# A change to a kernel

A Trainium2 kernel in raw Bass. Each change is traced through the code before it is run; then its result is given, and at the end why.

## The inputs

From the reference program:

~~~python
D_MODEL = 1024
BATCH = 1
SEQ = 128
DEPTH = 2
DEC_BATCH = 1
DEC_SEQ = 512
PAST_LEN = 128
GRID_W = 64
N_EVEN = (DEPTH + 1) // 2
N_ODD = DEPTH // 2
EPS = 1e-6
Q_BLOCK = 128
ROPE_BASE = 10000.0
B_HEADS = 8
B_KV_HEADS = 2
B_HEAD_DIM = 64
A_HEADS = 4
A_QK_DIM = 64
A_V_DIM = 128
A_CHUNK = 64
EVEN_IN = B_HEADS * B_HEAD_DIM + 2 * B_KV_HEADS * B_HEAD_DIM + A_HEADS * (2 * A_QK_DIM + 2 * A_V_DIM) + 4 * A_HEADS
EVEN_MIX = B_HEADS * B_HEAD_DIM + A_HEADS * A_V_DIM
C_HEADS = 8
C_Q_LORA = 384
C_KV_LORA = 256
C_NOPE = 64
C_ROPE = 32
C_V = 64
D_RNN = 512
RG_BLOCKS = 8
RG_BW = D_RNN // RG_BLOCKS
RG_C = 8.0
CONV_W = 4
CONV_LEFT = 2
ODD_IN = C_Q_LORA + C_KV_LORA + C_ROPE + 2 * D_RNN
ODD_MIX = C_HEADS * C_V + D_RNN
N_EXPERTS = 16
EXPERT_FF = 512
EC_CAPACITY = 2
kernel_name = 'hybrid_diffusion_prefix_step'
~~~

The reference program's inputs, by name, type and shape:

~~~text
x_prompt: float32 [1, 128, 1024]
x_sample: float32 [1, 512, 1024]
state_mlstm_C: float32 [1, 1, 2, 4, 64, 128]
state_mlstm_n: float32 [1, 1, 2, 4, 64]
state_mlstm_m: float32 [1, 1, 2, 4]
cache_gqa_k: float32 [1, 1, 128, 2, 64]
cache_gqa_v: float32 [1, 1, 128, 2, 64]
cache_mla_ckv: float32 [1, 1, 128, 256]
cache_mla_krope: float32 [1, 1, 128, 32]
state_rglru_h: float32 [1, 1, 2, 512]
c: float32 [1, 1024]
c_ctx: float32 [1024]
norm1_w: float32 [2, 1024]
norm2_w: float32 [2, 1024]
final_norm_w: float32 [1024]
ada_w: float32 [2, 1024, 6144]
ada_b: float32 [2, 6144]
ev_w_in: float32 [1, 1024, 2320]
ev_w_out: float32 [1, 1024, 1024]
gqa_q_norm: float32 [1, 64]
gqa_k_norm: float32 [1, 64]
mlstm_gate_b: float32 [1, 16]
mlstm_norm_w: float32 [1, 512]
od_w_in: float32 [1, 1024, 1696]
od_w_out: float32 [1, 1024, 1024]
mla_q_norm: float32 [1, 384]
mla_kv_norm: float32 [1, 256]
mla_w_uq: float32 [1, 384, 768]
mla_w_ukv: float32 [1, 256, 1024]
rg_conv_w: float32 [1, 4, 512]
rg_conv_b: float32 [1, 512]
rg_wa: float32 [1, 2, 8, 64, 64]
rg_ba: float32 [1, 2, 512]
rg_wx: float32 [1, 2, 8, 64, 64]
rg_bx: float32 [1, 2, 512]
rg_lambda: float32 [1, 2, 512]
router_w: float32 [2, 1024, 16]
exp_w_gate: float32 [2, 16, 1024, 512]
exp_w_up: float32 [2, 16, 1024, 512]
exp_w_down: float32 [2, 16, 512, 1024]
~~~

## The kernel

This version passes the check below. Parts that the changes do not touch are left out, as marked.

~~~python
import itertools
import math
from contextlib import ExitStack
import concourse.bass as bass
from concourse import mybir
F32 = mybir.dt.float32
F32R = mybir.dt.float32r
U32 = mybir.dt.uint32
I32 = mybir.dt.int32
BF16 = mybir.dt.bfloat16
ALU = mybir.AluOpType
ACT = mybir.ActivationFunctionType
AX = mybir.AxisListType
P = 128
D = 1024
KD = D // P
NS, NP = 512, 128
NT = NS + NP
TILES = NT // P
ST = NS // P
PT = ST
EPS = 1e-6
BH, BKV, BD = 8, 2, 64
AH, AQ, AV = 4, 64, 128
# ... lines 25 to 32 left out
CH, CQL, CKVL, CNOPE, CROPE, CV = 8, 384, 256, 64, 32, 64
CQK = CNOPE + CROPE
# ... lines 35 to 41 left out
class Steps:
    def __init__(self, eng, sem):
        self.eng, self.sem, self.n = eng, sem, 0
    def __call__(self, ins):
        self.n += 1
        ins.then_inc(self.sem, 1)
        return self.n
    def wait(self):
        self.eng.wait_ge(self.sem, self.n)
    def link(self, ins):
        self(ins)
        self.wait()
class Carve:
    def __init__(self, ap, at=0):
        self.ap, self.at = ap, at
    def __call__(self, *dims):
        n = 1
        for d in dims:
            n *= d
        assert self.at + n <= self.ap.shape[1], (self.at, n, self.ap.shape)
        a = self.ap[:, self.at:self.at + n]
        self.at += n
        if len(dims) == 1:
            return a
        names = "abcde"[:len(dims)]
        spec = "p (" + " ".join(names) + ") -> p " + " ".join(names)
        return a.rearrange(spec, **{k: v for k, v in zip(names[1:], dims[1:])})
def build(nc, A, O):
    ctx = ExitStack()
    with ctx:
# ... lines 72 to 86 left out
        def dram(name, shape):
            return nc.dram_tensor(name, shape, F32, kind="Internal").ap()
        x_rows = dram("x_rows", [NT, D])
        xm_rows = dram("xm_rows", [NT, D])
        mod_rows = dram("mod_rows", [2, 2, 6 * D])
        ring = sb("ring", [P, 6, 4096])
        xT = sb("xT", [P, KD, NT])
        xr = sb("xr", [P, TILES, D])
# ... lines 95 to 97 left out
        hold = sb("hold", [P, 2, D])
        psum = ctx.enter_context(nc.psum_tensor("psum", [P, 8, 512], F32))
# ... lines 100 to 102 left out
        ringf = ring[:, :, :].rearrange("p a b -> p (a b)")
        projf = proj[:, :, :].rearrange("p a b -> p (a b)")
        ring_r, xT_r, xr_r = rounded("ring", 6 * 4096), rounded("xT", KD * NT), rounded("xr", TILES * D)
# ... lines 106 to 124 left out
        def load_bias(sp, c, loaded):
            l, j = CHUNKS[c]
            for g in range(GRP):
                at = j * 2048 + g * 512
                sp.dma_start(modrow[32 * g:32 * g + 2, c % 2, :], A["ada_b"][l:l + 1, at:at + 512].to_broadcast([2, 512])).then_inc(loaded, 16)
        def chunk_rows(dve, own, c, banks):
            for g in range(GRP):
                q = slice(32 * g, 32 * g + 2)
                own(dve.tensor_tensor(modrow[q, c % 2, :], psum[q, banks[c % 2], :], modrow[q, c % 2, :], ALU.add))
            own.wait()
        def store_chunk(sp, c, stored):
            l, j = CHUNKS[c]
            for g in range(GRP):
                at = j * 2048 + g * 512
                sp.dma_start(mod_rows[l, :, at:at + 512], modrow[32 * g:32 * g + 2, c % 2, :]).then_inc(stored, 16)
# ... lines 140 to 142 left out
        xTl = xr_r.rearrange("p (t k c) -> p t k c", t=TILES, k=KD)
        GR = 52
        def cube(x, at, n):
            return x[:, at:at + KD * n].rearrange("p (k n) -> p k n", k=KD)
        def front_weight(i):
            c, n = FRONT_CUTS[i]
            raw_at = 2 * (i % 2) * 4096
            return cube(ringf, raw_at, n), cube(ring_r, raw_at + 4096, n), cube(ring_r, raw_at, n), A["ev_w_in"][0, :, c:c + n].rearrange("(k p) n -> p k n", p=P)
        R4 = Carve(ringf, 4 * 4096)
        gates = R4(8, P)
        g_f, g_i, g_b, g_a, g_m, g_w1, g_en, g_wk = (gates[:, i, :] for i in range(8))
        rhs = R4(2, 5)
        S8 = R4(5)
        mn8 = R4(1)
        mp52, nme, tmp5, tmp10, decw = R4(1), R4(1), R4(5), R4(10), R4(10)
        ZEROED = slice(4 * 4096, R4.at)
        nm_r = ring_r[:, R4.at:R4.at + P]
        R4(P)
# ... lines 161 to 166 stand in the diff
        XM = Carve(xm[:, :, :].rearrange("p a b -> p (a b)"))
        tabs, wqk, kc = XM(ST, 2, BD), XM(2, BD), XM(P)
        cols, dec = XM(4, GR), XM(2, 10)
        gtab = XM(8 + 5 + 10 + GR + GR)
        onehot_dh, onehot_step, onehot_dt, pick_raw, spread = (gtab[:, a:b] for a, b in ((0, 8), (8, 13), (13, 23), (23, 75), (75, 127)))
        selpair = XM(2, P)
# ... lines 173 to 179 stand in the diff
        carry = R2(2, 2, AV + 1)
        carryp = R2(2, 2, AV + 1)
        masks = R2(2, P)
        num_w = R2(512)
        identb = nc.alloc_sbuf_tensor_at("ml_ident", [P, P], BF16, offset=place["ring"] + 4 * R2.at)
        maskb = nc.alloc_sbuf_tensor_at("ml_masks", [P, 2, P], BF16, offset=place["ring"] + 4 * (R2.at + 64))
        assert R2.at + 64 + 128 <= 4 * 4096
        def col(kind, d, t, h=0, n=1):
            at = 32 * d + AH * t + h
            return cols[:, kind, at:at + n]
        def values_of(t, lo=0, n=AH):
            return proj[:, t, C_VA + 129 * lo:C_VA + 129 * (lo + n)].rearrange("p (h e) -> p h e", e=AV + 1)
        def front():
            s = {n: sem("f0_" + n) for n in ("consts", "cin", "silu", "fixed", "ada", "row_act", "row_dve", "modT", "modcol", "recip", "diag", "tmp", "tmpa", "xhigh",
                                             "gb", "ssq", "root", "own", "mown", "turned", "mm", "act", "dve",
                                             "used", "rows", "stored0", "stored1", "bias0", "bias1", "xlow", "whigh", "wlow", "zero", "m0", "tabs", "late", "ones",
                                             "gT", "gL", "gB", "rhs", "e8", "S", "mp", "gM", "gE", "decw", "cT", "cols", "pick", "bits",
                                             "sq", "hsum", "hroot", "normed", "kcache", "rot", "roped", "group", "g_act", "g_dve", "half", "out", "aown", "down")}
# ... lines 198 to 203 left out
            junk = turned_q.rearrange("p a b -> p (a b)")[:, 0:D]
            diag = roped.rearrange("p a b -> p (a b)")[:, 0:2 * P].rearrange("p (a c) -> p a c", a=2)
# ... lines 206 to 251 left out
            def heads(x):
                return x.rearrange("p (h d) -> p h d", d=BD)
            with nc.Block("front") as block:
                @block.sync
                def _(sp):
# ... lines 257 to 275 left out
                    sp.dma_start(c_rows[0:KD, :], A["c"].rearrange("a (k p) -> (a k) p", p=P)).then_inc(s["consts"], 16)
                    sp.dma_start(c_rows[KD:2 * KD, :], A["c_ctx"].rearrange("(k p) -> k p", p=P)).then_inc(s["consts"], 16)
                    sp.dma_start(c_rows[2 * KD:3 * KD, :], A["norm1_w"][0].rearrange("(k p) -> k p", p=P)).then_inc(s["consts"], 16)
                    sp.dma_start(c_rows[3 * KD:5 * KD, :], A["ada_b"][0, 0:2 * D].rearrange("(k p) -> k p", p=P)).then_inc(s["consts"], 16)
                    sp.dma_start(ident[:, :], A["ident"]).then_inc(s["consts"], 16)
                    for k in range(KD):
                        sp.dma_start(first_buf[k], piece_source(0, k)).then_inc(s_ada[k], 16)
                    for t in range(TILES):
                        sp.dma_start(xr[:, t, :], A["x_sample"][0, t * P:(t + 1) * P, :] if t < ST else A["x_prompt"][0]).then_inc(x_in[t], 16)
                        if t in (0, 4):
                            sp.dma_start(weights[t // 4][0], weights[t // 4][3]).then_inc(w_in[t // 4], 16)
                    sp.dma_start(gate_b, A["mlstm_gate_b"].to_broadcast([P, 16])).then_inc(s["gb"], 16)
                    sp.wait_ge(s["zero"], 1)
                    with nc.allow_non_contiguous_dma(reason="8 words"):
                        sp.dma_start(S8[0:8, 0:1], A["state_mlstm_m"][0, 0].rearrange("d (h e) -> (d h) e", e=1)).then_inc(s["m0"], 16)
# ... lines 291 to 323 left out
                def _(pe):
# ... lines 325 to 342 left out
                    def turn(n):
                        pe.wait_ge(s["diag"], n + 1)
                        if n >= 2:
                            pe.wait_ge(s["tmp"], n - 1)
# ... lines 347 to 351 left out
                        mm.then_inc(s["turned"], 1)
# ... lines 353 to 360 left out
                    def piece(n):
                        c, k = pieces[n]
                        pe.wait_ge(s_p[n % NMOD], 16 * (n // NMOD + 1))
                        if n == 0:
                            pe.wait_ge(s["tmp"], ST)
# ... lines 366 to 436 left out
                def _(act):
# ... lines 438 to 490 left out
                    for what, n in plan:
# ... lines 492 to 498 left out
                        elif what == "apply":
# ... lines 500 to 504 left out
                            for k in range(4, KD):
                                ins = act.activation(xm[:, n % 2, k * P:(k + 1) * P], bank(5 + 2 * (n % 2))[:, (k - 4) * P:(k - 3) * P], ACT.Identity,
                                                     scale=modcol[:, 1, k, c:c + 1], bias=modcol[:, 0, k, c:c + 1])
                            ins.then_inc(s["tmpa"], 1)
                            act.wait_ge(s["tmp"], n + 1)
# ... lines 510 to 517 left out
                        elif what == "norm_a":
                            act.wait_ge(s["act"], act_done(2 * TILES + n))
                            act.wait_ge(s["dve"], dve_done(2 * TILES + n))
                            if n >= 2:
                                act.wait_ge(s["roped"], n - 1)
                            act.activation(roped[:, n % 2, :], proj[:, n, 0:640], ACT.Square).then_inc(s["sq"], 1)
                            act.wait_ge(s["hsum"], n + 1)
                            act.activation(hroot[:, 10 * n:10 * n + 10], hsum[:, 10 * n:10 * n + 10], ACT.Sqrt, scale=1.0 / BD, bias=EPS).then_inc(s["hroot"], 1)
# ... lines 526 to 528 left out
                def _(dve):
                    own = Steps(dve, s["own"])
                    mown = Steps(dve, s["mown"])
                    def apply(t):
                        dve.wait_ge(s["turned"], t + 1)
# ... lines 534 to 538 left out
                        ins.then_inc(s["tmp"], 1)
                        dve.wait_ge(s["xhigh"], t + 1)
                        dve.tensor_tensor(xTl[:, t], xm[:, t % 2, :].rearrange("p (k c) -> p k c", k=KD), xTh[:, :, t * P:(t + 1) * P], ALU.subtract).then_inc(s["xlow"], 1)
# ... lines 542 to 552 left out
                    def weights_low(i):
                        raw, high, low = weights[i][0:3]
                        for k in range(0, KD, 2):
                            dve.wait_ge(s["whigh"], 4 * i + k // 2 + 1)
                            dve.tensor_tensor(low[:, k:k + 2, :], raw[:, k:k + 2, :], high[:, k:k + 2, :], ALU.subtract).then_inc(s["wlow"], 1)
# ... lines 558 to 574 left out
                    def gate(step):
                        both = ((slice(0, 20), P - 1), (slice(32, GR), 0))
                        if step == 1:
                            dve.wait_ge(s["zero"], 1)
# ... lines 579 to 608 left out
                        elif step == 3:
# ... lines 610 to 618 left out
                            dve.wait_ge(s["zero"], 2)
# ... lines 620 to 646 left out
                    def norm_c(t):
# ... lines 648 to 653 left out
                        dve.sem_inc(s["roped"], 1)
                    def group(g):
                        what, t = groups[g]
                        b = 4 + g % 2
                        if what == "kc":
                            dve.wait_ge(s["group"], g + 1)
                            own(dve.tensor_copy(kT[0][0:64, 0:P], psum[0:64, b, 0:P]))
                            dve.tensor_copy(kT[1][64:P, 0:P], psum[64:P, b, 0:P]).then_inc(s["g_dve"], 1)
                        elif what == "kmq":
                            dve.wait_ge(s["group"], g + 1)
                            own(dve.tensor_copy(kT[0][0:64, (t + 1) * P:(t + 2) * P], psum[0:64, b, 0:P]))
                            dve.tensor_copy(kT[1][64:P, (t + 1) * P:(t + 2) * P], psum[64:P, b, 0:P]).then_inc(s["g_dve"], 1)
# ... lines 666 to 668 left out
                    for what, n in plan:
# ... lines 670 to 674 left out
                        elif what == "xs":
                            dve.wait_ge(s["root"], n + 1)
                            dve.reciprocal(rstd[:, n:n + 1], rstd[:, n:n + 1]).then_inc(s["recip"], 1)
                            if n >= 2:
                                dve.wait_ge(s["turned"], n - 1)
# ... lines 680 to 691 left out
                        elif what == "norm_a":
                            dve.wait_ge(s["sq"], n + 1)
                            dve.tensor_reduce(hsum[:, 10 * n:10 * n + 10], heads(roped[:, n % 2, :]), AX.X, ALU.add).then_inc(s["hsum"], 1)
# ... lines 695 to 707 left out
                def _(pool):
                    pool.memset(ringf[:, ZEROED], 0.0).then_inc(s["zero"], 1)
                    pool.memset(nm_r.bitcast(F32), 0.0).then_inc(s["zero"], 1)
# ... lines 711 to 715 left out
                    for t in range(ST):
                        pool.wait_ge(s["normed"], t + 1)
                        if t >= 2:
                            pool.wait_ge(s["roped"], t - 1)
                        x = proj[:, t, 0:640].rearrange("p (h a u i) -> p h a u i", a=2, u=2, i=16)
                        o = turned_q[:, t % 2, :].rearrange("p (h a u i) -> p h a u i", a=2, u=2, i=16)
                        sn = tabs[:, t, 1, :].rearrange("p (a u i) -> p a u i", a=2, u=2)
# ... lines 723 to 740 stand in the diff
            KW = s2(4, AH, AQ)
            QW = s2(2, AH * AQ)
            mq1 = s2(2, 2, NS)
            sq = s2(512)
# ... lines 745 to 759 left out
            with nc.Block("mlstm") as block:
                @block.gpsimd
                def _(pool):
                    for n, (d, i) in enumerate(steps):
                        t = turn_of(d, i)
                        if n >= 2:
                            pool.wait_ge(s["qt"], n - 1)
                        pool.tensor_tensor(QW[:, n % 2, :].rearrange("p (h d) -> p h d", d=AQ), proj[:, t, C_QA:C_QA + AH * AQ].rearrange("p (h d) -> p h d", d=AQ),
# ... lines 768 to 773 stand in the diff
                        d, i = sums[u]
                        t = tile_of(d, i)
                        pe.wait_ge(s["kw"], u + 1)
                        if u >= 4:
# ... lines 778 to 790 left out
                    def bounds(i, d):
# ... lines 792 to 794 left out
                        pe.matmul(bank(2 + d).rearrange("p (i n) -> p i n", i=4), identb[:, :], maskb[:, d, :].unsqueeze(1).to_broadcast([P, 4, P]),
                                  start=True, stop=False, skip_group_check=True)
                        for n in range(4):
                            r, j = n // 2, n % 2
                            mm = pe.matmul(psum[:, 2 + d, n * P:(n + 1) * P], pick[0:64 + GR, 32 * d + AH * t + 2 * j + r:32 * d + AH * t + 2 * j + r + 1].to_broadcast([64 + GR, P]), nm_r[0:64 + GR, :],
# ... lines 800 to 824 left out
                    def turn(n):
                        t = order[n]
                        pe.wait_ge(s["ready"], n + 1)
                        if n >= 4:
                            pe.wait_ge(s["copied"], n - 3)
                        for k in range(4):
                            mm = pe.transpose(bank(n % 4)[:, k * P:(k + 1) * P], HA[:, t, k * P:(k + 1) * P], ident[:, :])
                        mm.then_inc(s["turned"], 1)
# ... lines 833 to 839 left out
                    for i, t in enumerate(order):
# ... lines 841 to 851 left out
                        if i:
                            pe.wait_ge(s["both"], i)
# ... lines 854 to 858 left out
                def _(act):
# ... lines 860 to 875 left out
                    def squares(i):
                        act.wait_ge(s["both"], i + 1)
# ... lines 878 to 889 left out
                    for i in range(TILES):
                        if i + 1 < TILES:
                            exponent(i + 1, 0)
                        if i == TILES - 1:
                            act.wait_ge(s["sq"], i)
                            act.activation(rs[:, 0:4 * i], ssq[:, 0:4 * i], ACT.Sqrt, scale=1.0 / AV, bias=EPS).then_inc(s["root"], 1)
# ... lines 896 to 900 left out
                    act.activation(rs[:, 4 * TILES - 4:4 * TILES], ssq[:, 4 * TILES - 4:4 * TILES], ACT.Sqrt, scale=1.0 / AV, bias=EPS).then_inc(s["last_root"], 1)
                    for n, t in enumerate(order):
                        act.wait_ge(s["turned"], n + 1)
                        act.activation(xT[:, 4:8, t * P:(t + 1) * P], bank(n % 4).rearrange("p (k c) -> p k c", k=4), ACT.Copy).then_inc(s["copied"], 1)
                @block.vector
                def _(dve):
                    own = Steps(dve, s["own"])
                    def weigh_keys(u):
# ... lines 909 to 912 left out
                        dve.tensor_tensor(KW[:, u % 4], proj[:, t, C_KA:C_KA + AH * AQ].rearrange("p (h d) -> p h d", d=AQ),
                                          col(3, d, t, 0, AH).unsqueeze(2).to_broadcast([P, AH, AQ]), ALU.mult).then_inc(s["kw"], 1)
# ... lines 915 to 945 left out
                    def backward(i):
# ... lines 947 to 955 left out
                        ins.then_inc(s["both"], 1)
# ... lines 957 to 962 left out
                    def gated(n):
# ... lines 964 to 968 left out
                        ins.then_inc(s["ready"], 1)
# ... lines 970 to 987 left out
                    dve.wait_ge(s["last_root"], 1)
# ... lines 989 to 991 left out
                def _(sp):
                    sp.wait_ge(s["carry"], len(sums))
                    for d in range(2):
                        for r in range(2):
                            sp.dma_start(O[2][0, 0, d, r::2].rearrange("j d e -> d j e"), carryp[r * 64:r * 64 + 64, d, :, 0:AV]).then_inc(s["h"], 16)
                            with nc.allow_non_contiguous_dma(reason="words"):
                                sp.dma_start(O[3][0, 0, d, r::2].rearrange("j (d e) -> d j e", e=1), carryp[r * 64:r * 64 + 64, d, :, AV:AV + 1]).then_inc(s["h"], 16)
# ... lines 999 to 1005 stand in the diff
            Pb = tmp(NB, NT)
            mx, nb, rsum, rr = (small[:, 300 + 8 * i:300 + 8 * i + NB] for i in range(4))
            units = [(h, t) for h in range(heads) for t in range(TILES)]
            wide = [t < ST for _, t in units]
            N = len(units)
            NSL = len(slots)
            HALF = NT // 2
# ... lines 1013 to 1019 stand in the diff
                return u % TILES == 3
            def wait_rows(eng, u):
                before = (u + TILES - 4) // TILES
                if by_act(u):
                    eng.wait_ge(s["na"], before + 1)
                else:
                    eng.wait_ge(s["n"], u - before + 1)
            with nc.Block(name) as block:
# ... lines 1028 to 1034 stand in the diff
                        h, t = units[u]
                        wait_rows(pe, u)
                        if u >= 1:
                            pe.wait_ge(s["c0"], u)
                        for j in range(TILES if wide[u] else 1):
                            mm = pe.transpose(psum[:, 4 + j // 4, (j % 4) * P:(j % 4 + 1) * P], Pb[:, u % NB, j * P:(j + 1) * P], ident[:, :])
                        mm.then_inc(s["t"], 1)
                    def values(pair):
# ... lines 1043 to 1046 left out
                        for j in range(TILES):
                            for r in range(2):
                                h = 2 * pair + r
                                pe.matmul(psum[64 * r:64 * r + 64, 6, :], v_of(h, 0, j), slots[h % NSL][:, j, :], start=(j == 0), stop=(j == TILES - 1))
                        for r in range(2):
                            h = 2 * pair + r
                            mm = pe.matmul(psum[64 * r:64 * r + 64, 7, 0:P], v_of(h, PT, 0), ctxT[:, h % 4, :], start=True, stop=True)
                        mm.then_inc(s["o"], 1)
                    for i in range(N + NB - 1):
                        if i < N:
                            h, t = units[i]
# ... lines 1058 to 1069 stand in the diff
                            turn(u)
                            if u % (2 * TILES) == 1 and u > 1:
                                values(u // (2 * TILES) - 1)
                    values(heads // 2 - 1)
                @block.vector
                def _(dve):
                    if "vector" in extra:
                        extra["vector"](dve)
                    own = Steps(dve, s["own"])
                    def take(pair):
                        dve.wait_ge(s["o"], pair + 1)
                        dve.tensor_copy(xT[:, pair, 0:NS], psum[:, 6, :]).then_inc(s["out"], 1)
                        dve.tensor_copy(xT[:, pair, NS:NT], psum[:, 7, 0:P]).then_inc(s["out"], 1)
                    for i in range(N + NB - 1):
                        if i < N:
                            dve.wait_ge(s["s"], i + 1)
                            own.link(dve.tensor_reduce(mx[:, i % NB:i % NB + 1], scores(i), AX.XY if wide[i] else AX.X, ALU.max))
                            if i >= NB:
                                dve.wait_ge(s["p"], i - NB + 1)
                            dve.tensor_scalar(nb[:, i % NB:i % NB + 1], mx[:, i % NB:i % NB + 1], -scale, None, ALU.mult).then_inc(s["max"], 1)
# ... lines 1090 to 1095 left out
                        if i >= NB - 1:
# ... lines 1097 to 1101 left out
                            if wide[u]:
                                dve.tensor_copy(slots[h % NSL][:, :, t * P:(t + 1) * P], psum[:, 4:6, :].rearrange("p a (b c) -> p (a b) c", c=P)[:, 0:TILES, :]).then_inc(s["c0"], 1)
# ... lines 1104 to 1111 left out
                def _(act):
                    if "scalar" in extra:
                        extra["scalar"](act)
                    for i in range(N + NB - 1):
                        if i < N:
# ... lines 1117 to 1119 left out
                            act.activation(rows(i), scores(i), ACT.Exp, bias=nb[:, i % NB:i % NB + 1], scale=scale,
                                           accum_out=rsum[:, i % NB:i % NB + 1]).then_inc(s["p"], 1)
                        if 1 <= i <= N and by_act(i - 1):
                            u = i - 1
                            act.wait_ge(s["sum"], u + 1)
                            act.activation(Pb[:, u % NB, :], Pb[:, u % NB, :], ACT.Copy, scale=rr[:, u % NB:u % NB + 1]).then_inc(s["na"], 1)
                @block.gpsimd
                def _(pool):
                    if "gpsimd" in extra:
                        extra["gpsimd"](pool)
                    for u in range(N):
# ... lines 1131 to 1133 left out
                        w = NT if wide[u] else P
                        pool.tensor_scalar(Pb[:, u % NB, 0:w], Pb[:, u % NB, 0:w], rr[:, u % NB:u % NB + 1], None, ALU.mult).then_inc(s["n"], 1)
        idx = sb("idx", [CAP, NE], I32)
        gate = sb("gate", [CAP, NE])
        wv = ringf[:, 0:2 * 4096].rearrange("p (k n) -> p k n", k=KD)
# ... lines 1139 to 1154 stand in the diff
        for e in range(1, NE):
            EXPERT_ORDER += [(0, e), (1, e), (2, e - 1)]
        EXPERT_ORDER.append((2, NE - 1))
        PLACE_OF = {w: m for m, w in enumerate(EXPERT_ORDER)}
        NSLOT, NHIGH, HW = 8, 6, 2048
        SLOT_AT = (4, 5, 2, 3, 0, 1, 6, 7)
        span_of = {n: place[n] for n in ("ring", "xT", "xr")}
        assert span_of["xT"] == span_of["ring"] + 4 * 6 * 4096 and span_of["xr"] == span_of["xT"] + 4 * KD * NT
        wraw = [nc.alloc_sbuf_tensor_at(f"wraw{i}", [P, 4096], F32, offset=place["ring"] + 4 * 4096 * SLOT_AT[i]) for i in range(NSLOT)]
        wlow = [nc.alloc_sbuf_tensor_at(f"wlow{i}", [P, 4096], F32R, offset=place["ring"] + 4 * 4096 * SLOT_AT[i]) for i in range(NSLOT)]
        def load_weights(sp, l, m, ready):
            n, e = EXPERT_ORDER[m]
            src = A[EXPERT_W[n]][l, e].rearrange("(p k) n -> p (k n)", p=P)
            sp.dma_start(wraw[m % NSLOT][:, :], src).then_inc(ready[m % NSLOT], 16)
        def expert_semaphores(l):
            return [sem(f"x{l}_w{i}") for i in range(NSLOT)]
        def out_and_route(l, early, ready):
            s = {n: sem(f"o{l}_{n}") for n in ("mods", "mm", "gx", "x", "sq", "root", "own", "xm", "turned", "copied",
                                              "lg", "mx", "ex", "pt", "pown", "recip", "aff", "affT", "top", "it", "st", "row0", "row1",
                                              "whigh", "wlow", "xhigh", "xlow")}
            cs = Carve(projf)
            mods, nw = cs(2, 2, D), cs(D)
            junk = cs(D)
# ... lines 1178 to 1180 left out
            affT = cs(NT)
# ... lines 1182 to 1189 left out
            with nc.Block(f"out_{l}") as block:
                @block.sync
                def _(sp):
                    for cond in range(2):
                        for j in range(2):
                            sp.dma_start(mods[:, cond, j, :], mod_rows[l, cond:cond + 1, (3 + j) * D:(4 + j) * D].to_broadcast([P, D])).then_inc(s["mods"], 16)
                    sp.dma_start(nw, A["norm2_w"][l:l + 1, :].to_broadcast([P, D])).then_inc(s["mods"], 16)
                    with nc.allow_non_contiguous_dma(reason="64-byte rows"):
                        sp.dma_start(rw, A["router_w"][l].rearrange("(k p) e -> p k e", p=P)).then_inc(s["mods"], 16)
                    for m in range(2):
                        load_weights(sp, l, m, ready)
                    for t in range(TILES):
                        sp.wait_ge(s["x"], 2 * (t + 1))
                        sp.dma_start(x_rows[t * P:(t + 1) * P, :], xr[:, t, :]).then_inc(s["st"], 16)
# ... lines 1204 to 1213 left out
                def _(pe):
# ... lines 1215 to 1229 left out
                    def turn(t):
                        pe.wait_ge(s["xm"], t + 1)
                        for h in range(2):
                            if t >= 1:
                                pe.wait_ge(s["copied"], 2 * (t - 1) + h + 1)
                            for k in range(4):
                                mm = pe.transpose(bank(4 + h)[:, k * P:(k + 1) * P], xm[:, t % 2, (4 * h + k) * P:(4 * h + k + 1) * P], ident[:, :])
                            mm.then_inc(s["turned"], 1)
                    def logits(t):
                        pe.wait_ge(s["copied"], 2 * t + 2)
# ... lines 1240 to 1269 left out
                def _(dve):
                    own = Steps(dve, s["own"])
                    def residual(t, h):
                        u = 2 * t + h
                        dve.wait_ge(s["mm"], u + 1)
                        dve.tensor_tensor(g, bank(u % 4), hold[:, t // ST, h * 512:(h + 1) * 512], ALU.mult).then_inc(s["gx"], 1)
                        dve.wait_ge(s["gx"], u + 1)
                        dve.tensor_tensor(xr[:, t, h * 512:(h + 1) * 512], xr[:, t, h * 512:(h + 1) * 512], g, ALU.add).then_inc(s["x"], 1)
                        dve.wait_ge(s["x"], u + 1)
                    def norm(t):
                        dve.wait_ge(s["root"], t + 1)
                        own.link(dve.reciprocal(rstd[:, t:t + 1], rstd[:, t:t + 1]))
                        if t >= 2:
                            dve.wait_ge(s["turned"], 2 * (t - 1))
# ... lines 1284 to 1288 left out
                    def softmax_start(c):
# ... lines 1290 to 1292 left out
                        dve.tensor_tensor(soft[:, q], v, mxs[:, q].unsqueeze(2).to_broadcast([P, q.stop - q.start, NE]), ALU.subtract).then_inc(s["mx"], 1)
                    def softmax_end(c):
# ... lines 1295 to 1298 left out
                        dve.tensor_tensor(soft[:, q], soft[:, q], sums[:, q].unsqueeze(2).to_broadcast([P, q.stop - q.start, NE]), ALU.mult).then_inc(s["aff"], 1)
                    LO, AT, ROUNDS = (0, NS), (0, CAPS), (CAPS // 8, CAPP // 8)
# ... lines 1301 to 1303 left out
                    def choose(c, lo, hi):
                        a = affT[0:NE, LO[c]:(LO + (NT,))[c + 1]]
                        for r in range(lo, hi):
                            at = AT[c] + 8 * r
# ... lines 1308 to 1312 left out
                    def rows_low(t):
                        dve.wait_ge(s["xhigh"], t + 1)
                        dve.tensor_tensor(xT_r.rearrange("p (k n) -> p k n", k=KD)[:, :, t * P:(t + 1) * P], xT[:, :, t * P:(t + 1) * P], xh[:, t % 2],
                                          ALU.subtract).then_inc(s["xlow"], 1)
                    rows_low(0)
                    for q in range(4):
                        dve.wait_ge(s["whigh"], q + 1)
                        dve.tensor_tensor(wv_low[:, 2 * q:2 * q + 2, :], wv[:, 2 * q:2 * q + 2, :], wv_high[:, 2 * q:2 * q + 2, :], ALU.subtract).then_inc(s["wlow"], 1)
                    rows_low(1)
                    dve.wait_ge(early["gm"], 32)
                    dve.wait_ge(early["x"], 16 * TILES)
# ... lines 1324 to 1339 left out
                    dve.wait_ge(s["turned"], 2 * (PT - 1))
# ... lines 1341 to 1355 left out
                def _(pool):
                    own = Steps(pool, s["pown"])
                    pool.wait_ge(early["gm"], 32)
                    pool.wait_ge(early["x"], 16 * TILES)
                    pool.wait_ge(s["mods"], 16 * 6)
                    for h in range(2):
# ... lines 1362 to 1364 left out
                        pool.tensor_tensor(xr[:, PT, half], xr[:, PT, half], g2[:, h, :], ALU.add).then_inc(s["x"], 1)
# ... lines 1366 to 1669 left out
        kT2 = Carve(ringf, 10752)(CH, NT + P)
# ... lines 1671 to 1688 left out
        def odd_ahead():
# ... lines 1690 to 1712 left out
            def vector_before(dve):
                own = Steps(dve, s["own"])
# ... lines 1715 to 1717 left out
                for c in range(2):
                    scale = par[:, 2 * KD * c + KD:2 * KD * (c + 1)]
# ... lines 1720 to 1726 left out
        def odd_front(x_in):
# ... lines 1728 to 1774 left out
            with nc.Block("odd_front") as block:
# ... lines 1776 to 1931 left out
                def _(act):
# ... lines 1933 to 1993 left out
                    for what, n in plan:
# ... lines 1995 to 2001 left out
                        elif what == "apply":
# ... lines 2003 to 2006 left out
                            for k in range(4, KD):
                                ins = act.activation(xm[:, n % 2, k * P:(k + 1) * P], bank(5 + 2 * (n % 2))[:, (k - 4) * P:(k - 3) * P], ACT.Identity,
                                                     scale=par[:, c + KD + k:c + KD + k + 1], bias=par[:, c + k:c + k + 1])
# ... lines 2010 to 2026 left out
                        elif what == "sq":
                            act.wait_ge(s["dve"], dve_done(N - 1))
                            act.wait_ge(s["act"], act_done(PO1_END - 1))
                            for t in range(TILES):
# ... lines 2031 to 2035 left out
                                act.activation(bank(6, CKVL), po[:, t, CQL:KR0], ACT.Square, scale=CKVL ** -0.5, accum_out=ssq2[:, 2 * t + 1:2 * t + 2]).then_inc(s["sq"], 1)
# ... lines 2037 to 2039 left out
                        elif what == "scan":
                            act.wait_ge(s["b"], n + 1)
                            act.activation(th[n], th[n], ACT.Sqrt, scale=-1.0).then_inc(s["sqrt"], 1)
# ... lines 2043 to 2062 left out
                def _(dve):
                    own = Steps(dve, s["own"])
                    def apply(t):
                        dve.wait_ge(s["turned"], t + 1)
# ... lines 2067 to 2072 left out
                        ins.then_inc(s["tmp"], 1)
                        dve.wait_ge(s["xhigh"], t + 1)
                        dve.tensor_tensor(xTl[:, t], xm[:, t % 2, :].rearrange("p (k c) -> p k c", k=KD), xTh[:, :, t * P:(t + 1) * P], ALU.subtract).then_inc(s["xlow"], 1)
                    def weights_low(i):
                        raw, high, low = odd_w[i][0:3]
                        for k in range(0, KD, 2):
                            if i >= 2:
                                dve.wait_ge(s["whigh"], 4 * (i - 2) + k // 2 + 1)
                            dve.tensor_tensor(low[:, k:k + 2, :], raw[:, k:k + 2, :], high[:, k:k + 2, :], ALU.subtract).then_inc(s["wlow"], 1)
# ... lines 2082 to 2141 left out
                    for what, n in plan:
# ... lines 2143 to 2146 left out
                        elif what == "add":
                            dve.wait_ge(x_in[n], 16)
                            dve.wait_ge(s["sel"], n + 1)
                            dve.tensor_tensor(xr[:, n, :], xr[:, n, :], psum[:, SEL_BANK[n]:SEL_BANK[n] + 2, :].rearrange("p a n -> p (a n)"), ALU.add).then_inc(s["add"], 1)
                        elif what == "xs":
                            dve.wait_ge(s["root"], n + 1)
                            dve.reciprocal(rstd[:, n:n + 1], rstd[:, n:n + 1]).then_inc(s["recip"], 1)
                            if n >= 2:
                                dve.wait_ge(s["turned"], n - 1)
# ... lines 2156 to 2177 left out
                def _(pool):
                    pool.memset(rgbd, 0.0).then_inc(s["zero"], 1)
                    for lo, hi in ((0, XS), (XS + NS, XPR), (XPR + NP, XL)):
                        pool.memset(xp[:, :, lo:hi], 0.0).then_inc(s["zero"], 1)
# ... lines 2182 to 2184 left out
                    for n in range(8):
                        pool.wait_ge(s["sg"], 2 * n + 2)
                        for (lo, w), at in zip(SPANS, (0, CP)):
                            pool.tensor_tensor(It[n][:, lo:lo + w], It[n][:, lo:lo + w], xc[n // 2][:, at:at + w], ALU.mult).then_inc(s["y"], 1)
                    for f in range(4):
                        pool.wait_ge(s["h"], 4 * f + 4)
                        pool.tensor_copy(cend[:, f:f + 1], th[2 * f][:, NT - 1:NT]).then_inc(s["cend"], 1)
# ... lines 2192 to 2196 left out
                    for h in range(1, CH):
                        pool.tensor_copy(kT2[64:96, h, :], kT2[64:96, 0, :]).then_inc(s["krd"], 1)
# ... lines 2199 to 2202 left out
        def final_norm(x_in):
# ... lines 2204 to 2208 left out
            with nc.Block("final_norm") as block:
                @block.sync
                def _(sp):
                    sp.dma_start(nw, A["final_norm_w"].rearrange("(a n) -> a n", a=1).to_broadcast([P, D])).then_inc(s["w"], 16)
                    for t in range(TILES):
                        sp.wait_ge(s["y"], t + 1)
                        dst = O[1][0, t * P:(t + 1) * P, :] if t < ST else O[0][0]
                        sp.dma_start(dst, xr[:, t, :]).then_inc(s["out"], 16)
# ... lines 2217 to 2224 left out
                def _(act):
                    for t in range(TILES):
                        act.wait_ge(s["add"], t + 1)
                        act.activation(junk, xr[:, t, :], ACT.Square, accum_out=ssq[:, t:t + 1]).then_inc(s["sq"], 1)
                        act.wait_ge(s["sq"], t + 1)
                        act.activation(rstd[:, t:t + 1], ssq[:, t:t + 1], ACT.Sqrt, scale=1.0 / D, bias=EPS).then_inc(s["root"], 1)
                @block.vector
                def _(dve):
                    def add(t):
                        dve.wait_ge(x_in[t], 16)
                        dve.wait_ge(s["sel"], t + 1)
                        dve.tensor_tensor(xr[:, t, :], xr[:, t, :], psum[:, SEL_BANK[t]:SEL_BANK[t] + 2, :].rearrange("p a n -> p (a n)"), ALU.add).then_inc(s["add"], 1)
                    add(0)
                    add(1)
                    for t in range(TILES):
# ... lines 2240 to 2244 left out
                        dve.scalar_tensor_tensor(out=xr[:, t, :], in0=xr[:, t, :], scalar=rstd[:, t:t + 1], in1=nw, op0=ALU.mult, op1=ALU.mult).then_inc(s["y"], 1)
                        if t + 2 < TILES:
                            add(t + 2)
        front()
# ... lines 2249 to 2256 stand in the diff
                return vctx[:, g * 64:g * 64 + 64]
            return proj[:, (j - 1) if t < ST else PT, C_VB + g * 64:C_VB + g * 64 + 64]
# ... lines 2259 to 2266 stand in the diff
        experts(0, ready, odd_ahead(), x_in)
        odd_front(x_in)
        clear_semaphores()
        early = {n: sem("e1_" + n) for n in ("w", "gm", "x")}
# ... lines 2271 to 2277 stand in the diff
        x_in = [sem(f"x2_in{t}") for t in range(TILES)]
        experts(1, ready, None, x_in)
        final_norm(x_in)
# ... lines 2281 to 2311 left out
def kernel(**inputs):
# ... lines 2313 to 2316 left out
    arrays, A = {}, {}
    for name, a in [*inputs.items(), *tables().items()]:
        a = np.ascontiguousarray(a)
        arrays[f"in_{name}_dram"] = a
        A[name] = nc.dram_tensor(f"in_{name}_dram", a.shape, mybir.dt.from_np(a.dtype), kind="ExternalInput").ap()
# ... lines 2322 to 2325 left out
~~~

## The check

Each version is built for the chip and then run in the instruction-level simulator with its race detector on. The run must end, and the outputs must be finite and agree with the reference within bounds. A version can fail by a data race, a semaphore race, a deadlock, NaN or inf, wrong values, a read of memory that it has not written, or a refusal by the build. The simulator fills memory that was never written with NaN and refuses most reads of bytes that still belong to an earlier tile. The race detector takes semaphore waits and drains, with what follows from them, as order. Queue order serves between TensorE's matmuls and transposes, except in the row-tile case below; on another engine it does not order a compute instruction's write after an earlier compute instruction's read, whatever the distance. It also counts as data races, when nothing orders them, two engines on one PSUM bank and 32-partition quadrant, reads included; two matmuls from different row tiles of one tiling mode into one bank and quadrant; and two Pool instructions in which different Q7 cores both read or both write the same 16 partitions, the cores being counted from each operand's start partition. A wait on an engine's compute instruction covers its earlier compute instructions. Most reads of SBUF or PSUM bytes last written under another tensor's name are refused, padding included.

## Change 1, to the kernel above

~~~diff
--- before.py
+++ after.py
@@ -161,6 +161,7 @@
         one = R4(1)
         pick = ring_r[:, R4.at:R4.at + GR]
         R4(GR)
+        ROPED_AT = R4.at
         roped = R4(2, 640)
         turned_q = R4(2, 640)
         graw = R4(4, TILES, AH)
@@ -173,7 +174,11 @@
         gate_b = small[:, 192:208]
         R2 = Carve(ringf, 2 * 4096)
         qT = R2(4, NT)
+        K_AT = (R2.at, ROPED_AT)
         kT = [R2(NT + P), roped.rearrange("p a b -> p (a b)")[:, 0:NT + P]]
+        k_high = [ring_r[:, at:at + NT + P] for at in K_AT]
+        k_low = [ring_r[:, at:at + NT + P] for at in (5 * 4096 + 4 * NT, 5 * 4096 + 5 * NT + P)]
+        q_pair = xr_r.rearrange("p (h n) -> p h n", h=BH)
         vctx = R2(BKV * BD)
         ML_AT = R2.at
         mqT, mkT = R2(2, NT), R2(2, NT)
@@ -723,18 +728,13 @@
                         for u in range(2):
                             for a in range(2):
                                 pool.tensor_tensor(o[:, :, a, u, :], x[:, :, a, 1 - u, :], sn[:, a, u, :].unsqueeze(1).to_broadcast([P, 10, 16]), ALU.mult).then_inc(s["rot"], 1)
-                    pool.wait_ge(s["roped"], TILES)
-                    pool.memset(kT[1][0:64, :], 0.0).then_inc(s["zero"], 1)
-                    pool.wait_ge(s["mm"], 4 * TILES)
-                    pool.memset(kT[0][64:P, :], 0.0).then_inc(s["zero"], 1)
                     pool.wait_ge(s["late"], 16 * 11)
-                    pool.wait_ge(s["zero"], 4)
                     pool.tensor_copy(identb[:, :], ident[:, :]).then_inc(s["bits"], 1)
                     pool.tensor_copy(maskb[:, :, :], masks).then_inc(s["bits"], 1)
         def mlstm():
             s = {n: sem("ml_" + n) for n in ("kw", "upd", "carry", "qw", "qt", "qc", "ow",
                                              "mask", "E", "st", "W", "inter", "out", "own", "dn", "fwd", "both", "sq", "root",
-                                             "last_root", "ready", "turned", "copied", "h")}
+                                             "last_root", "halves", "ready", "turned", "copied", "h")}
             s2 = Carve(ringf)
             E = s2(2, 2, 4, P)
             CS = s2(2, ST - 1, 2, AV + 1)
@@ -768,6 +768,23 @@
                                            col(1, d, t, 0, AH).unsqueeze(2).to_broadcast([P, AH, AQ]), ALU.mult).then_inc(s["qw"], 1)
                     for t in range(TILES):
                         pool.tensor_tensor(OA[:, t], OA[:, t], w, ALU.mult).then_inc(s["ow"], 1)
+                    halves = Steps(pool, s["halves"])
+                    both = (slice(0, 64), slice(64, P))
+                    def key_halves(g):
+                        own, other = both[g], both[1 - g]
+                        halves.link(pool.tensor_copy(k_low[g][own], kT[g][own]))
+                        halves(pool.tensor_copy(k_high[g][other], k_low[g][own]))
+                        halves.link(pool.tensor_tensor(k_low[g][own], kT[g][own], k_low[g][own], ALU.subtract))
+                        halves(pool.tensor_copy(k_high[g][own], kT[g][own]))
+                        halves.link(pool.tensor_copy(k_low[g][other], k_low[g][own]))
+                    def query_halves(g):
+                        own, other = both[g], both[1 - g]
+                        four = slice(4 * g, 4 * g + 4)
+                        halves.link(pool.tensor_copy(q_pair[own, four], qT[own]))
+                        halves.link(pool.tensor_tensor(q_pair[other, four], qT[own], q_pair[own, four], ALU.subtract))
+                    for g in range(2):
+                        key_halves(g)
+                        query_halves(g)
                 @block.tensor
                 def _(pe):
                     def add_sum(u):
@@ -999,7 +1016,7 @@
                     with nc.allow_non_contiguous_dma(reason="words"):
                         sp.dma_start(O[4][0, 0].rearrange("d (h e) -> (d h) e", e=1), mn8[0:8]).then_inc(s["h"], 16)
                     sp.wait_ge(s["h"], 16 * 9)
-        def attention(name, heads, scale, q_of, k_of, v_of, slots, tmp, extra=None):
+        def attention(name, heads, scale, q_of, k_of, v_of, slots, tmp, extra=None, short=0):
             s = {n: sem(f"{name}_{n}") for n in ("s", "max", "p", "sum", "n", "na", "t", "c0", "o", "out", "own")}
             extra = extra or {}
             NB = 4
@@ -1013,7 +1030,7 @@
             ctxT = xm[:, 0, 0:4 * P].rearrange("p (h n) -> p h n", h=4)
             def scores(u):
                 b = 2 * (u % 2)
-                return psum[:, b:b + 2, 0:HALF] if wide[u] else psum[:, b, 0:P]
+                return psum[:, b:b + 2, 0:HALF] if wide[u] else psum[:, b, short:short + P]
             def rows(u):
                 return Pb[:, u % NB, :].rearrange("p (a n) -> p a n", a=2) if wide[u] else Pb[:, u % NB, 0:P]
             def by_act(u):
@@ -1028,7 +1045,7 @@
                 @block.sync
                 def _(sp):
                     if "sync" in extra:
-                        extra["sync"](sp)
+                        extra["sync"](sp, s["p"])
                 @block.tensor
                 def _(pe):
                     def turn(u):
@@ -1058,12 +1075,11 @@
                             b = 2 * (i % 2)
                             if i >= 2:
                                 pe.wait_ge(s["p"], i - 1)
-                            k = k_of(h, t)
-                            if wide[i]:
-                                for a in range(2):
-                                    mm = pe.matmul(psum[:, b + a, 0:HALF], q_of(h, t), k[:, a * HALF:(a + 1) * HALF], start=True, stop=True)
-                            else:
-                                mm = pe.matmul(psum[:, b, 0:P], q_of(h, t), k, start=True, stop=True)
+                            parts = k_of(h, t)
+                            for a in range(2 if wide[i] else 1):
+                                w = slice(a * HALF, (a + 1) * HALF) if wide[i] else slice(0, short + P)
+                                for n, k in enumerate(parts):
+                                    mm = pe.matmul(psum[:, b + a, 0:w.stop - w.start], q_of(h, t), k[:, w], start=(n == 0), stop=(n == len(parts) - 1))
                             mm.then_inc(s["s"], 1)
                         if i >= NB - 1:
                             u = i - NB + 1
@@ -1139,16 +1155,22 @@
         wv_low = ring_r[:, 0:2 * 4096].rearrange("p (k n) -> p k n", k=KD)
         wv_high = ring_r[:, 2 * 4096:4 * 4096].rearrange("p (k n) -> p k n", k=KD)
         def out_loads(l, w_out, s):
-            def issue(sp):
+            def issue(sp, scored):
                 sp.dma_start(wv, w_out.rearrange("(k p) n -> p k n", p=P)).then_inc(s["w"], 16)
+                if l == 0:
+                    for cond in range(2):
+                        sp.dma_start(hold[:, cond, :], mod_rows[l, cond:cond + 1, 2 * D:3 * D].to_broadcast([P, D])).then_inc(s["gm"], 16)
                 for t in range(TILES):
+                    if l == 0:
+                        sp.wait_ge(scored, TILES * (((t + 1) * D - 1) // NT + 1))
                     if l:
                         src = x_rows[t * P:(t + 1) * P, :]
                     else:
                         src = A["x_sample"][0, t * P:(t + 1) * P, :] if t < ST else A["x_prompt"][0]
                     sp.dma_start(xr[:, t, :], src).then_inc(s["x"], 16)
-                for cond in range(2):
-                    sp.dma_start(hold[:, cond, :], mod_rows[l, cond:cond + 1, 2 * D:3 * D].to_broadcast([P, D])).then_inc(s["gm"], 16)
+                if l:
+                    for cond in range(2):
+                        sp.dma_start(hold[:, cond, :], mod_rows[l, cond:cond + 1, 2 * D:3 * D].to_broadcast([P, D])).then_inc(s["gm"], 16)
             return issue
         EXPERT_W = ("exp_w_gate", "exp_w_up", "exp_w_down")
         EXPERT_ORDER = [(0, 0), (1, 0)]
@@ -2249,8 +2271,8 @@
         mlstm()
         clear_semaphores()
         def even_keys(h, t):
-            k = kT[h // 4]
-            return k[:, 0:NT] if t < ST else k[:, NT:NT + P]
+            keys = slice(0, NT) if t < ST else slice(NT - P, NT + P)
+            return [k[h // 4][:, keys] for k in (k_high, k_low)]
         def even_values(h, t, j):
             g = h // 4
             if t < ST and j == 0:
@@ -2259,8 +2281,8 @@
         early = {n: sem("e0_" + n) for n in ("w", "gm", "x")}
         tmp = Carve(ringf, ML_AT)
         slots = [proj[:, :, 0:512], proj[:, :, C_QA:C_QA + 512], tmp(TILES, NS), tmp(TILES, NS)]
-        attention("gqa", BH, BD ** -0.5, lambda h, t: qT[:, h % 4, t * P:(t + 1) * P],
-                  even_keys, even_values, slots, Carve(ringf, 5 * 4096), extra={"sync": out_loads(0, A["ev_w_out"][0], early)})
+        attention("gqa", BH, BD ** -0.5, lambda h, t: q_pair[:, h, t * P:(t + 1) * P],
+                  even_keys, even_values, slots, Carve(ringf, 5 * 4096), extra={"sync": out_loads(0, A["ev_w_out"][0], early)}, short=P)
         ready = expert_semaphores(0)
         out_and_route(0, early, ready)
         x_in = [sem(f"x1_in{t}") for t in range(TILES)]
@@ -2271,7 +2293,7 @@
         tmp = Carve(ringf, MLA_TOP)
         slots = SLOT_C + [tmp(TILES, NS), tmp(TILES, NS)]
         attention("mla", CH, CQK ** -0.5, lambda h, t: qT2[0:CQK, h, t * P:(t + 1) * P],
-                  lambda h, t: kT2[0:CQK, h, 0:NT] if t < ST else kT2[0:CQK, h, NT:NT + P],
+                  lambda h, t: [kT2[0:CQK, h, 0:NT] if t < ST else kT2[0:CQK, h, NT:NT + P]],
                   lambda h, t, j: v2[j if t < ST else TILES][:, h * CV:(h + 1) * CV], slots, tmp, extra={"sync": out_loads(1, A["od_w_out"][0], early)})
         ready = expert_semaphores(1)
         out_and_route(1, early, ready)
~~~

### Trace

1. The diff, hunk by hunk.
   - Carving: `ROPED_AT` names the offset of `roped`. `k_high` (F32R, over the bytes of `kT`), `k_low` (F32R, in ring slot 5) and `q_pair` (F32R, over `xr`) are new names.
   - `front`, gpsimd: two memsets of the unused halves of `kT` go, with three waits (`roped`, `mm`, `zero` at 4).
   - `mlstm`: semaphore `halves` is added. Gpsimd gains `key_halves` and `query_halves` after the `OA` multiplies.
   - `attention`: gains a `short` parameter. Narrow scores are read at columns `short:short + P`. The sync extra receives `s["p"]`. Scores become a sum over `parts`.
   - `out_loads`: for layer 0, `hold` loads move first and each `xr` load waits on `scored`. Layer 1 keeps its order.
   - Calls: gqa uses `q_pair`, two key parts and `short=P`. mla wraps its key in a list.

2. Sizes. `k_low[0]` starts at 20480 + 2560 = 23040 and ends at 23808. `k_low[1]` starts at 20480 + 3200 + 128 = 23808 and ends at 24576 = 6 * 4096, exactly the end of the ring. `Pb = tmp(NB, NT)` from `Carve(ringf, 5 * 4096)` takes 4 * 640 = 2560 words, 20480 to 23040, so it stops where `k_low[0]` begins. `q_pair` has 8 * 640 = 5120 = TILES * D words. `roped` holds 1280 words, and `k_high[1]` takes 768 of them. All are in bounds.

3. Removed memsets. Which waits went with them? `zero` still gets the two increments at the top of the gpsimd body, and the printed vector waits ask for 1 and 2. The only printed wait for 4 is deleted too. The bytes that the memsets filled are now written by `k_high[g][other]` before the score matmuls read them. No printed wait is stranded.

4. `key_halves(0)`: own = partitions 0 to 63, other = 64 to 127. Number its five instructions K1 to K5.
   - K1: `halves.link(pool.tensor_copy(k_low[g][own], kT[g][own]))`, count 1, then a wait for 1.
   - K2: `halves(pool.tensor_copy(k_high[g][other], k_low[g][own]))`, count 2, no wait.
   - K3: `halves.link(pool.tensor_tensor(k_low[g][own], kT[g][own], k_low[g][own], ALU.subtract))`, count 3, then a wait for 3.
   - K4: `halves(pool.tensor_copy(k_high[g][own], kT[g][own]))`, count 4, no wait.
   - K5: `halves.link(pool.tensor_copy(k_low[g][other], k_low[g][own]))`, count 5, then a wait for 5.

5. Is K3 ordered after K2? K2 reads `k_low[0][0:64]`, ring words 23040 to 23808 of partitions 0 to 63. K3 writes exactly those words, replacing the rounded key by the remainder. `Steps.__call__` only attaches `then_inc`. `Steps.link` issues its instruction first and calls `wait()` afterwards. So the wait belonging to K3 stands behind K3, and the last wait before K3 is the one for count 1, which covers K1 alone. No other engine's semaphore is waited on between them. Only Pool queue order separates K2's read from K3's write.

6. Does queue order suffice here? The check states that on an engine other than TensorE it does not order a write after an earlier read, whatever the distance. The Trainium skill's page "GPSIMD Engine Reference" says that an instruction's completion gates only what waits on its semaphore and does not hold back the next Pool instruction. The start partition is 0 for both accesses, so the same cores 0 to 3 serve them, and on silicon each core would finish its share of K2 first. That makes a wrong value unlikely, but it does not supply the semaphore order that the detector requires. The overlap is a write after a read on identical bytes, with no wait or drain between. The question stays open against the code.

7. The same pair in `key_halves(1)`: own = 64 to 127, `k_low[1]` at 23808 to 24576. K2 there reads them and K3 writes them with the same missing wait, at counts 9 and 10: seven earlier steps are five keys and two queries. The pattern occurs twice.

8. K4 beside K5: K4 reads `kT[g][own]` and writes `k_high[g][own]` over the same words. K5 reads `k_low[g][own]` and writes `k_low[g][other]`. These are disjoint. K3's read of `kT` ends before K4 through the wait for 3. K2 writes `k_high[g][other]`, disjoint from the `kT[g][own]` read by K3. The names also agree: `kT[g][own]` was last written under the plain ring name, and K4 is the last to read it. These close.

9. `query_halves(0)`: the first copy rounds `qT[0:64]` into `q_pair[0:64, 0:4]`, and link waits. The subtraction then writes `q_pair[64:128, 0:4]` from partitions 0 to 63, and link waits again. The shapes are [64, 4, 640] on every operand. For g = 1, heads 4 to 7 have high in 64 to 127 and low in 0 to 63. Both instructions are linked, in contrast to K2. Core counting from the start partition uses cores 0 to 3 throughout. The change of base between g = 0 and g = 1 stands behind a wait, and the 128-partition `OA` multiplies are covered by the wait on K1. This closes.

10. Arithmetic. Rows of `q_pair` are high and low of the query. `k_high` duplicates the rounded key in both halves, and `k_low` duplicates the remainder. The two matmuls sum (qh + ql)·kh and (qh + ql)·kl, a full product. For g = 0, K2 fills `k_high[other]` with the high part if it runs before K3 takes effect. The intended values are right.

11. Narrow scores: `keys = slice(NT - P, NT + P)` is 256 columns. `w = slice(0, 256)` writes bank columns 0 to 255, and `scores` reads 128 to 255, which are keys 640 to 767, the former prompt keys. mla has `short=0` and one part, so its matmul is as before. Accumulation runs `start` on n = 0 and `stop` on the last, within one bank. This closes.

12. `xr` loads against `q_pair`: t = 0 ends at word 1023, 1023 // 640 = 1, so the wait is for 5 * 2 = 10 exponentials, heads 0 and 1. For t = 2, 3071 // 640 = 4 gives 25. For t = 4, 5119 // 640 = 7 gives 40 = N. Each exponential follows its unit's matmuls through `s["s"]`, so the reads are finished. No cycle appears, since `p` does not depend on `xr`.

13. Whether `HA` or another `mlstm` buffer lies over `xr` or ring slot 5 is in left-out lines and is not guessed at. The same holds for earlier users of `hold`.

14. Ranking. The unordered pair K2 and K3 is present on every schedule, since no printed wait lies between them, and it is met in `mlstm` before gqa begins. Values, bounds, the DMA gating and the semaphore counts close. The forecast is a data race on `k_low[0][0:64]` between the copy into `k_high[other]` and the following subtraction.

Verdict before the run: it fails with a data race (chance of passing: 9 in 100).

### Result

The version passed the check. It also gave the right result on a Trainium2 chip.

## Why change 1 passed

A near version read memory that it had not written, or went out of bounds:

~~~text
RuntimeError: Attempt to read data for sbuf tensor ring (id: 6) accessed memory that's potentially conflicting with
  - ring_rounded_49 (line 78, 
~~~

From that version to this one:

~~~diff
--- before.py
+++ after.py
@@ -179,8 +179,5 @@
         k_high = [ring_r[:, at:at + NT + P] for at in K_AT]
         k_low = [ring_r[:, at:at + NT + P] for at in (5 * 4096 + 4 * NT, 5 * 4096 + 5 * NT + P)]
-        k_low_words = [ringf[:, at:at + NT + P] for at in (5 * 4096 + 4 * NT, 5 * 4096 + 5 * NT + P)]
-        k_high_words = [ringf[:, at:at + NT + P] for at in K_AT]
         q_pair = xr_r.rearrange("p (h n) -> p h n", h=BH)
-        q_pair_words = xr[:, :, :].rearrange("p a b -> p (a b)").rearrange("p (h n) -> p h n", h=BH)
         vctx = R2(BKV * BD)
         ML_AT = R2.at
@@ -777,13 +774,13 @@
                         own, other = both[g], both[1 - g]
                         halves.link(pool.tensor_copy(k_low[g][own], kT[g][own]))
-                        halves(pool.tensor_copy(k_high[g][other], k_low_words[g][own]))
-                        halves.link(pool.tensor_tensor(k_low[g][own], kT[g][own], k_low_words[g][own], ALU.subtract))
+                        halves(pool.tensor_copy(k_high[g][other], k_low[g][own]))
+                        halves.link(pool.tensor_tensor(k_low[g][own], kT[g][own], k_low[g][own], ALU.subtract))
                         halves(pool.tensor_copy(k_high[g][own], kT[g][own]))
-                        halves.link(pool.tensor_copy(k_low[g][other], k_low_words[g][own]))
+                        halves.link(pool.tensor_copy(k_low[g][other], k_low[g][own]))
                     def query_halves(g):
                         own, other = both[g], both[1 - g]
                         four = slice(4 * g, 4 * g + 4)
                         halves.link(pool.tensor_copy(q_pair[own, four], qT[own]))
-                        halves.link(pool.tensor_tensor(q_pair[other, four], qT[own], q_pair_words[own, four], ALU.subtract))
+                        halves.link(pool.tensor_tensor(q_pair[other, four], qT[own], q_pair[own, four], ALU.subtract))
                     for g in range(2):
                         key_halves(g)
~~~

The easiest place to break was the reuse of `k_low` as both output and input in `key_halves`. The first instruction writes `k_low[g][own]`, a slice of `ring_r`. The next two must read those words under the same name. Here they do: `halves(pool.tensor_copy(k_high[g][other], k_low[g][own]))`, and the subtraction takes `k_low[g][own]` as its second input.

The near version read them through `k_low_words`, a slice of `ringf`. Its message refuses a read "for sbuf tensor ring" that conflicts with `ring_rounded_49`. The check's rule is that most reads of bytes last written under another tensor's name are refused. The message names no instruction; the copy from `k_low_words[g][own]` is the likely first one. `q_pair_words` over `xr` has the same shape, but no run shows it failing.

The pair the trace blamed is real in order: that copy reads `k_low[g][own]`, then the subtraction writes it with no wait between. For both values of g, all operands span 64 partitions, so cores 0 to 3, counted from the operand's start, serve the read and the write alike. The Trainium skill's "GPSIMD Engine Reference" has a core start the next instruction after finishing its share of the last. The detector accepted the pair; the check's printed sentence on a write after a read reads otherwise.

The trace in hindsight. Step 6 went wrong. It found that "the same cores 0 to 3 serve them" and that each core would finish its share first. It then let the general sentence on writes after reads decide, and step 14 called the race present on every schedule.

It assumed that the detector reports this pair under that sentence. The check's Pool clause concerns different Q7 cores, and the starts in `k_high[g][other], k_low[g][own]` and `k_low[g][own], kT[g][own], k_low[g][own]` show equal cores on the shared bytes. That is an argument for safety on the chip; the printed check states no exemption for equal cores, and only the result shows that the pair is accepted. Step 7 finds the same pair for g = 1; the missing wait it names is real, but it is not a race for the detector there either.

Step 8 tested names only for `kT`. No step asked under which name `k_low` and `q_pair` are read back; the near version failed on such a read of `ring`, the tensor under `k_low`. The counts in steps 2, 7 and 12 hold.

To carry over. When a Pool sequence rounds into an overlay and reads the result back, check that each read uses the name that last wrote the bytes. Between a Pool read and a later Pool write of the same bytes put a wait or an explicit drain: the printed check states no exemption for equal Q7 cores, counted from each operand's start partition, though the pair here was accepted.
